# Splitting the closing product and RMS norm of the second output row tile into column pieces

A Trainium2 kernel in Tile, reviewed for correctness before it was run.

## The reference

~~~python
import jax, jax.numpy as jnp
from jax import lax
import numpy as np
D_MODEL = 1024
BATCH = 1
SEQ = 512
DEPTH = 1
ROPE_THETA = 10000.0
NORM_EPS = 1e-6
GN_EPS = 1e-5
RET_HEADS = 4
RET_DK = 64
RET_DV = 128
RET_CHUNK = 128
NSA_HEADS = 8
NSA_KV_HEADS = 2
NSA_DK = 64
NSA_GROUP = NSA_HEADS // NSA_KV_HEADS
CMP_BLOCK = 32
CMP_STRIDE = 16
CMP_HID = 256
SLC_BLOCK = 64
SLC_TOPK = 16
SLC_LOCAL = 2
WINDOW = 512
NSA_QBLOCK = 128
SEL_BIG = 1e9
NEG = -1e30
D_RET = RET_HEADS * RET_DV
D_NSA = NSA_HEADS * NSA_DK
D_MIX = D_RET + D_NSA
RET_QK = RET_HEADS * RET_DK
NSA_KV = NSA_KV_HEADS * NSA_DK
NSA_GATES = 3 * NSA_HEADS
SPLITS = [RET_QK, RET_QK, D_RET, D_RET, D_NSA] + [NSA_KV] * 6 + [NSA_GATES]
IN_COLS = sum(SPLITS)
D_FF = 2816
CONV_WIDTH = 3
kernel_name = 'hybrid_retention_nsa_convffn_sandwich'
def rms_norm(x, w):
    xf = x.astype(jnp.float32)
    y = xf * lax.rsqrt(jnp.mean(xf * xf, axis=-1, keepdims=True) + NORM_EPS)
    return (y * w.astype(jnp.float32)).astype(x.dtype)
def rope_angles(pos, dim):
    inv = 1.0 / (ROPE_THETA ** (jnp.arange(0, dim, 2, dtype=jnp.float32) / dim))
    ang = pos.astype(jnp.float32)[:, None] * inv[None, :]
    return jnp.cos(ang), jnp.sin(ang)
def apply_rope(x, cos, sin):
    x1, x2 = jnp.split(x, 2, axis=-1)
    c = cos[:, None, :]
    s = sin[:, None, :]
    return jnp.concatenate([x1 * c - x2 * s, x1 * s + x2 * c], axis=-1)
def masked_softmax(s, mask):
    s = jnp.where(mask, s, NEG)
    m = jnp.max(s, axis=-1, keepdims=True)
    e = jnp.where(mask, jnp.exp(s - m), 0.0)
    return e / jnp.maximum(jnp.sum(e, axis=-1, keepdims=True), 1e-30)
def retention(q, k, v, g, gn_w, cos, sin):
    f32 = jnp.float32
    B, S = q.shape[0], q.shape[1]
    H, C = RET_HEADS, RET_CHUNK
    N = S // C
    q = apply_rope(q.astype(f32), cos, sin)
    k = apply_rope(k.astype(f32), cos, sin) * (RET_DK ** -0.5)
    v = v.astype(f32).reshape(B, S, H, RET_DV)
    qc = q.reshape(B, N, C, H, RET_DK).transpose(0, 3, 1, 2, 4)
    kc = k.reshape(B, N, C, H, RET_DK).transpose(0, 3, 1, 2, 4)
    vc = v.reshape(B, N, C, H, RET_DV).transpose(0, 3, 1, 2, 4)
    log_gamma = jnp.log(1.0 - 2.0 ** (-5.0 - jnp.arange(H, dtype=f32)))
    i = jnp.arange(C, dtype=f32)
    diff = i[:, None] - i[None, :]
    decay = jnp.where(diff >= 0, jnp.exp(log_gamma[:, None, None] * jnp.maximum(diff, 0.0)), 0.0)
    scores = jnp.einsum('bhnid,bhnjd->bhnij', qc, kc) * decay[None, :, None]
    o_inner = jnp.einsum('bhnij,bhnje->bhnie', scores, vc)
    zeta = jnp.exp(log_gamma[:, None] * (C - 1.0 - i)[None, :])
    xi = jnp.exp(log_gamma[:, None] * (i + 1.0)[None, :])
    kv = jnp.einsum('bhnjd,bhnje->bhnde', kc * zeta[None, :, None, :, None], vc)
    chunk_decay = jnp.exp(log_gamma * C)[None, :, None, None]
    def step(state, kv_n):
        return state * chunk_decay + kv_n, state
    _, prev = lax.scan(step, jnp.zeros((B, H, RET_DK, RET_DV), f32), kv.transpose(2, 0, 1, 3, 4))
    prev = prev.transpose(1, 2, 0, 3, 4)
    o_cross = jnp.einsum('bhnid,bhnde->bhnie', qc, prev) * xi[None, :, None, :, None]
    o = (o_inner + o_cross).transpose(0, 2, 3, 1, 4).reshape(B, S, H, RET_DV)
    mu = jnp.mean(o, axis=-1, keepdims=True)
    var = jnp.mean(jnp.square(o - mu), axis=-1, keepdims=True)
    o = ((o - mu) * lax.rsqrt(var + GN_EPS)).reshape(B, S, D_RET) * gn_w.astype(f32)
    return jax.nn.silu(g.astype(f32)) * o
def compress(kv, pos_emb, w1, w2):
    B, S, G, D = kv.shape
    n_cmp = (S - CMP_BLOCK) // CMP_STRIDE + 1
    idx = (np.arange(n_cmp)[:, None] * CMP_STRIDE + np.arange(CMP_BLOCK)[None, :]).astype(np.int32)
    blocks = kv[:, idx] + pos_emb.astype(jnp.float32)[None, None, :, None, :]
    flat = blocks.transpose(0, 1, 3, 2, 4).reshape(B, n_cmp, G, CMP_BLOCK * D)
    hid = jax.nn.gelu(flat @ w1.astype(jnp.float32))
    return hid @ w2.astype(jnp.float32)
def nsa(q, k_cmp, v_cmp, k_slc, v_slc, k_win, v_win, gate_logits,
        cmp_k_pos, cmp_k_w1, cmp_k_w2, cmp_v_pos, cmp_v_w1, cmp_v_w2, cos, sin):
    f32 = jnp.float32
    B, S = q.shape[0], q.shape[1]
    G, R, D, QB = NSA_KV_HEADS, NSA_GROUP, NSA_DK, NSA_QBLOCK
    q = apply_rope(q.astype(f32), cos, sin) * (D ** -0.5)
    kc = compress(k_cmp.astype(f32), cmp_k_pos, cmp_k_w1, cmp_k_w2)
    vc = compress(v_cmp.astype(f32), cmp_v_pos, cmp_v_w1, cmp_v_w2)
    n_cmp = kc.shape[1]
    cmp_start = np.arange(n_cmp) * CMP_STRIDE
    cmp_end = (cmp_start + CMP_BLOCK - 1).astype(np.int32)
    ccos, csin = rope_angles(jnp.asarray(cmp_end), D)
    kc = apply_rope(kc, ccos, csin)
    ks = apply_rope(k_slc.astype(f32), cos, sin)
    kw = apply_rope(k_win.astype(f32), cos, sin)
    n_slc = S // SLC_BLOCK
    topk = min(SLC_TOPK, n_slc)
    slc_start = np.arange(n_slc) * SLC_BLOCK
    overlap = ((cmp_start[:, None] < slc_start[None, :] + SLC_BLOCK)
               & (cmp_start[:, None] + CMP_BLOCK > slc_start[None, :])).astype(np.float32)
    qg = q.reshape(B, S, G, R, D).transpose(0, 2, 3, 1, 4)
    kc_g = kc.transpose(0, 2, 1, 3)
    vc_g = vc.transpose(0, 2, 1, 3)
    ks_blk = ks.reshape(B, n_slc, SLC_BLOCK, G, D).transpose(0, 3, 1, 2, 4)
    vs_blk = v_slc.astype(f32).reshape(B, n_slc, SLC_BLOCK, G, D).transpose(0, 3, 1, 2, 4)
    pad = ((0, 0), (0, 0), (WINDOW, 0), (0, 0))
    kw_pad = jnp.pad(kw.transpose(0, 2, 1, 3), pad)
    vw_pad = jnp.pad(v_win.astype(f32).transpose(0, 2, 1, 3), pad)
    nqb = S // QB
    q_blocks = qg.reshape(B, G, R, nqb, QB, D).transpose(3, 0, 1, 2, 4, 5)
    bi = jnp.arange(B)[:, None, None, None]
    gi = jnp.arange(G)[None, :, None, None]
    jsl = jnp.arange(n_slc, dtype=jnp.int32)
    def block_fn(args):
        qb, blk = args
        t = blk * QB + jnp.arange(QB, dtype=jnp.int32)
        valid_c = jnp.asarray(cmp_end)[None, :] <= t[:, None]
        p_cmp = masked_softmax(jnp.einsum('bgrtd,bgnd->bgrtn', qb, kc_g), valid_c)
        o_cmp = jnp.einsum('bgrtn,bgnd->bgrtd', p_cmp, vc_g)
        imp = jnp.einsum('bgrtn,nj->bgtj', p_cmp, overlap)
        qblk = t // SLC_BLOCK
        blk_valid = jsl[None, :] <= qblk[:, None]
        forced = (jsl[None, :] == 0) | (blk_valid & (jsl[None, :] > qblk[:, None] - SLC_LOCAL))
        score = jnp.where(forced, SEL_BIG, jnp.where(blk_valid, imp, -SEL_BIG))
        _, sel = lax.top_k(score, topk)
        kg = ks_blk[bi, gi, sel]
        vg = vs_blk[bi, gi, sel]
        tok = sel[..., None] * SLC_BLOCK + jnp.arange(SLC_BLOCK, dtype=jnp.int32)
        smask = (tok <= t[None, None, :, None, None]).reshape(B, G, 1, QB, topk * SLC_BLOCK)
        s_slc = jnp.einsum('bgrtd,bgtksd->bgrtks', qb, kg).reshape(B, G, R, QB, topk * SLC_BLOCK)
        p_slc = masked_softmax(s_slc, smask).reshape(B, G, R, QB, topk, SLC_BLOCK)
        o_slc = jnp.einsum('bgrtks,bgtksd->bgrtd', p_slc, vg)
        kwb = lax.dynamic_slice_in_dim(kw_pad, blk * QB, WINDOW + QB, axis=2)
        vwb = lax.dynamic_slice_in_dim(vw_pad, blk * QB, WINDOW + QB, axis=2)
        kpos = blk * QB - WINDOW + jnp.arange(WINDOW + QB, dtype=jnp.int32)
        wmask = (kpos[None, :] <= t[:, None]) & (kpos[None, :] > t[:, None] - WINDOW) & (kpos[None, :] >= 0)
        p_win = masked_softmax(jnp.einsum('bgrtd,bgsd->bgrts', qb, kwb), wmask)
        o_win = jnp.einsum('bgrts,bgsd->bgrtd', p_win, vwb)
        return o_cmp, o_slc, o_win
    o_cmp, o_slc, o_win = lax.map(block_fn, (q_blocks, jnp.arange(nqb, dtype=jnp.int32)))
    def to_bshd(o):
        return o.transpose(1, 0, 4, 2, 3, 5).reshape(B, S, NSA_HEADS, D)
    gates = jax.nn.sigmoid(gate_logits.astype(f32)).reshape(B, S, 3, NSA_HEADS)[..., None]
    out = gates[:, :, 0] * to_bshd(o_cmp) + gates[:, :, 1] * to_bshd(o_slc) + gates[:, :, 2] * to_bshd(o_win)
    return out.reshape(B, S, D_NSA)
def conv_ffn(x, w_up, conv_w, w_down):
    u = x @ w_up
    c = u.shape[-1]
    u = lax.conv_general_dilated(u, conv_w[:, None, :].astype(u.dtype), window_strides=(1,),
                                 padding=[(CONV_WIDTH - 1, 0)],
                                 dimension_numbers=('NWC', 'WIO', 'NWC'),
                                 feature_group_count=c)
    gate, val = jnp.split(u, 2, axis=-1)
    return (jax.nn.gelu(gate) * val) @ w_down
def setup_inputs(seed: int = 0) -> dict:
    key = jax.random.key(seed)
    ks = jax.random.split(key, 20)
    L = DEPTH
    def nrm(k, shape, scale):
        return jax.random.normal(k, shape, jnp.float32) * scale
    def gain(k, shape):
        return 1.0 + 0.02 * jax.random.normal(k, shape, jnp.float32)
    return {
        'x': nrm(ks[0], (BATCH, SEQ, D_MODEL), 1.0),
        'norm_mix_pre': gain(ks[1], (L, D_MODEL)),
        'w_in': nrm(ks[2], (L, D_MODEL, IN_COLS), D_MODEL ** -0.5),
        'ret_gn_w': gain(ks[3], (L, D_RET)),
        'cmp_k_pos': nrm(ks[4], (L, CMP_BLOCK, NSA_DK), 0.02),
        'cmp_k_w1': nrm(ks[5], (L, CMP_BLOCK * NSA_DK, CMP_HID), (CMP_BLOCK * NSA_DK) ** -0.5),
        'cmp_k_w2': nrm(ks[6], (L, CMP_HID, NSA_DK), CMP_HID ** -0.5),
        'cmp_v_pos': nrm(ks[7], (L, CMP_BLOCK, NSA_DK), 0.02),
        'cmp_v_w1': nrm(ks[8], (L, CMP_BLOCK * NSA_DK, CMP_HID), (CMP_BLOCK * NSA_DK) ** -0.5),
        'cmp_v_w2': nrm(ks[9], (L, CMP_HID, NSA_DK), CMP_HID ** -0.5),
        'w_out': nrm(ks[10], (L, D_MIX, D_MODEL), D_MIX ** -0.5),
        'norm_mix_post': gain(ks[11], (L, D_MODEL)),
        'norm_ffn_pre': gain(ks[12], (L, D_MODEL)),
        'ffn_w_up': nrm(ks[13], (L, D_MODEL, 2 * D_FF), D_MODEL ** -0.5),
        'ffn_conv': nrm(ks[14], (L, CONV_WIDTH, 2 * D_FF), CONV_WIDTH ** -0.5),
        'ffn_w_down': nrm(ks[15], (L, D_FF, D_MODEL), D_FF ** -0.5),
        'norm_ffn_post': gain(ks[16], (L, D_MODEL)),
    }
def reference(x, norm_mix_pre, w_in, ret_gn_w, cmp_k_pos, cmp_k_w1, cmp_k_w2,
              cmp_v_pos, cmp_v_w1, cmp_v_w2, w_out, norm_mix_post, norm_ffn_pre,
              ffn_w_up, ffn_conv, ffn_w_down, norm_ffn_post):
    B, S, _ = x.shape
    cos, sin = rope_angles(jnp.arange(S, dtype=jnp.int32), NSA_DK)
    split_at = [int(v) for v in np.cumsum(SPLITS)[:-1]]
    for l in range(DEPTH):
        h = rms_norm(x, norm_mix_pre[l])
        proj = h @ w_in[l]
        (rq, rk, rv, rg, nq, kcm, vcm, ksl, vsl, kwn, vwn, ng) = jnp.split(proj, split_at, axis=-1)
        y_ret = retention(rq.reshape(B, S, RET_HEADS, RET_DK), rk.reshape(B, S, RET_HEADS, RET_DK),
                          rv, rg, ret_gn_w[l], cos, sin)
        kv = lambda a: a.reshape(B, S, NSA_KV_HEADS, NSA_DK)
        y_nsa = nsa(nq.reshape(B, S, NSA_HEADS, NSA_DK), kv(kcm), kv(vcm), kv(ksl), kv(vsl), kv(kwn), kv(vwn), ng,
                    cmp_k_pos[l], cmp_k_w1[l], cmp_k_w2[l], cmp_v_pos[l], cmp_v_w1[l], cmp_v_w2[l], cos, sin)
        mix = jnp.concatenate([y_ret, y_nsa], axis=-1).astype(x.dtype) @ w_out[l]
        x = x + rms_norm(mix, norm_mix_post[l])
        h = rms_norm(x, norm_ffn_pre[l])
        x = x + rms_norm(conv_ffn(h, ffn_w_up[l], ffn_conv[l], ffn_w_down[l]), norm_ffn_post[l])
    return x
_drawn_inputs = setup_inputs
def setup_inputs(seed=0):
    import zlib
    import numpy as np
    out = dict(_drawn_inputs(seed))
    spreads = {}
    factors = {'ret_gn_w': 3.929,
     'cmp_k_pos': 64.0,
     'cmp_v_pos': 6.579,
     'norm_mix_post': 3.439,
     'norm_ffn_pre': 3.483,
     'norm_ffn_post': 17.482}
    for name, (base, spread) in spreads.items():
        noise = np.random.default_rng([zlib.crc32(name.encode()), seed]).standard_normal(out[name].shape)
        drawn = base * np.exp(spread * noise) if base else spread * noise
        out[name] = __import__('jax').numpy.asarray(drawn.astype(out[name].dtype))
    for name, factor in factors.items():
        out[name] = (out[name] * factor).astype(out[name].dtype)
    return out
~~~

## The kernel before

This version passed the check below.

Parts that the change does not touch are left out, as marked.

~~~python
from contextlib import ExitStack
import numpy as np
import concourse.bacc as bacc
import concourse.bass as bass
import concourse.tile as tile
from concourse import mybir
F32 = mybir.dt.float32
F32R = mybir.dt.float32r
AF = mybir.ActivationFunctionType
ALU = mybir.AluOpType
AX = mybir.AxisListType
P = 128
NC = 32
D = 1024
S = 512
NT = 4
KT = 8
NF = 2816 // P
NEG = -1e30
RH = 4
GELU_C = 0.7978845608028654
ORDER = (1, 2, 3, 0)
FILL = (17.3, 16.1, 17.8, 15.1, 5)
SCALE = "ADP"
EAGER = 200.0
ENGS = (0, 1, 1, 0)
SLACK = 20.0
SLOPE = 0
# ... lines 29 to 43 left out
def _constants():
# ... lines 45 to 65 left out
    cc, cs = _rope_tables(np.tile(end, 4), 64)
# ... lines 67 to 70 left out
def _layout(inp):
# ... lines 72 to 100 left out
    pos = np.stack([np.tile(f(f"cmp_{kv}_pos")[0].reshape(2, 16, 64).transpose(2, 0, 1), (2, 1, 1)) for kv in "kv"], 2)
# ... lines 102 to 109 left out
PE, ACT, DVE, POOL, SP = "tensor", "scalar", "vector", "gpsimd", "sync"
WAIT = {PE: (0, 197, 197, 197, 100), ACT: (275, 34, 142, 195, 100), DVE: (210, 150, 127, 160, 100),
        POOL: (205, 61, 60, 95, 100), SP: (160, 160, 160, 160, 0)}
WAIT = {a: dict(zip((PE, ACT, DVE, POOL, SP), w)) for a, w in WAIT.items()}
HAM = 3413.0
OUTS = ("out", "accum_out", "ap")
def size(ap):
    return int(np.prod([n for _, n in ap.ap[1:]]))
class _Op:
    __slots__ = ("idx", "alts", "rank", "deps", "nwait", "users", "news", "tiles", "start", "end", "eng", "ready", "gelu", "floor", "load", "port", "late")
class _Plan:
    def __init__(self, nc):
# ... lines 122 to 129 left out
    def tile(self, pool, shape, dt, name, tag, bufs):
        t = pool.tile(shape, dt, name=name, tag=tag, bufs=bufs)
# ... lines 132 to 353 left out
def _body(ctx, tc, io, out, soff, coff):
    nc = tc.nc
    cp = ctx.enter_context(tc.tile_pool(name="cp", bufs=1))
    st = ctx.enter_context(tc.tile_pool(name="st", bufs=4))
    gp = ctx.enter_context(tc.tile_pool(name="gp", bufs=1))
    pp = ctx.enter_context(tc.tile_pool(name="pp", bufs=1, space=bass.MemoryType.PSUM))
# ... lines 360 to 368 left out
    def s4(shape, dt=F32, n="s"):
        return plan.tile(gp, shape, dt, nm(n), "s4", 12)
    def av(shape, dt=F32, n="a"):
        return plan.tile(gp, shape, dt, nm(n), "av", 4)
    def vv(shape, dt=F32, n="v"):
        return plan.tile(gp, shape, dt, nm(n), "vv", 2)
    def k8(shape, dt=F32, n="k"):
        return plan.tile(gp, shape, dt, nm(n), "k8", 5)
    def s2(shape, dt=F32, n="t"):
        return plan.tile(gp, shape, dt, nm(n), "s2", 6)
    def f2(shape, dt=F32, n="t"):
        return plan.tile(gp, shape, dt, nm(n), "f2", 6)
    def pt(shape, dt=F32, n="P"):
        return plan.tile(gp, shape, dt, nm(n), "P", 8)
    def small(shape, dt=F32, n="ce"):
        return plan.tile(gp, shape, dt, nm(n), "ce", 4)
    def tiny(shape, n="y"):
        return plan.tile(gp, shape, F32, nm(n), "tiny", 16)
    def keep(shape, dt=F32, n="c"):
        n = nm(n)
        return plan.tile(cp, shape, dt, n, n, 1)
    def acc(n="acc"):
        return plan.tile(pp, [P, 512], F32, nm(n), "acc", 4)
    def mps(n="m"):
        return plan.tile(pp, [P, 512], F32, nm(n), "m", 3)
    def pvps(n="pv"):
        return plan.tile(pp, [P, 512], F32, nm(n), "pv", 1)
    def copy(o, i, scale=None, engs="A"):
        k = {} if scale is None else {"scale": scale}
        alts = {}
# ... lines 399 to 411 left out
    def loadw(src, a, b, wide=False, raw=None, queues=(sync, sync), pieces=1):
        raw = raw or plan.tile(st, [P, a, b], F32, nm("raw"), "raw", 2)
# ... lines 414 to 419 left out
        return raw, plan.tile(st, [P, a, b], F32R, nm("wh"), "wh", 4), plan.tile(st, [P, a, b], F32R, nm("wl"), "wl", 4)
    def castw(src, a, b, wide=False, spare=False):
# ... lines 422 to 424 left out
        elif spare:
            wh, wl = (plan.tile(st, [P, a, b], F32R, nm(n), "raw", 2) for n in ("wh", "wl"))
        else:
            wh, wl = (plan.tile(st, [P, a, b], F32R, nm(n), n, 4) for n in ("wh", "wl"))
# ... lines 429 to 431 left out
        return wh, wl
    def splitw(w, q=slice(None), eng=dve, hi="A"):
        raw, wh, wl = w
        copy(wh[:, q], raw[:, q], engs=hi)
# ... lines 436 to 477 left out
    gnw = keep([P, 512], F32, "gnw")
    def rsqrt(o, var, n):
        pool.tensor_tensor(o, var, mhalf[:, :n], op=ALU.pow)
    ss = keep([P, 4], F32, "ss")
# ... lines 482 to 496 left out
    def mm3(o, ah, al, bh, bl, start, stop, **k):
        pe.matmul(o, ah, bh, start=start, stop=False, **k)
        pe.matmul(o, ah, bl, start=False, stop=False, **k)
        pe.matmul(o, al, bh, start=False, stop=stop, **k)
    class Chunk:
        def __init__(self, src, lh, ll, ncols, evac, first=0):
# ... lines 503 to 505 left out
        def part(self, js, pre=None):
            if 0 < plan.rank <= 20 and js[0] >= self.first:
                W = {j: castw(self.src[j], 2, self.n, spare=j == 0) for j in js}
            else:
                W = {j: pre or nextw(self.src[j], 2, self.n, eng=dve if plan.rank else dve_pool) for j in js}
# ... lines 511 to 514 left out
            for j, a, t in order:
                wh, wl = W[j]
                ts = slice(t * P, (t + 1) * P)
                mm3(self.acc[t][:, :self.n], self.lh[j][:, a, ts], self.ll[j][:, a, ts], wh[:, a, :], wl[:, a, :],
                    j == 0 and a == 0, j == 3 and a == 1)
                if j == 3 and a == 1:
                    self.evac(t, self.acc[t])
        def run(self):
            for j in range(4):
                self.part([j])
    def rope(o, xr, nh, t, outdup=False, split=None, eng=dve):
        temp = f2
        ct = ropeC[:, t, :].unsqueeze(1)
# ... lines 528 to 536 left out
        elif split:
            for i, o in enumerate(split):
                eng.tensor_tensor(o.rearrange("p (h d) -> p h d", h=4), a[:, 4 * i:4 * i + 4, :],
                                  b[:, 4 * i:4 * i + 4, :], op=ALU.add)
# ... lines 541 to 550 left out
    G = []
    def ev_rg(t, a):
        g = G[0][:, t, :]
        th = f2([P, 512], n="th")
        act.activation(th, a, AF.Tanh, scale=hrstd[:, t:t + 1])
        copy(g, a, scale=hrstd[:, t:t + 1])
        dve.scalar_tensor_tensor(g, th, 1.0, g, op0=ALU.add, op1=ALU.mult)
        dve_pool.tensor_tensor(g, g, gnw, op=ALU.mult)
    KH, KL = k8([P, 2, 2, NC + S], F32R, "KH"), k8([P, 2, 2, NC + S], F32R, "KL")
    TC = [k8([P, 16, 2, 2, 32], F32R, "Tc") for _ in range(2)]
# ... lines 561 to 564 left out
    def ev_k(t, a):
        xr = pt([P, 4, 64], n="xr")
        copy(xr, a[:, 0:256].rearrange("p (h d) -> p h d", h=4), scale=rstd[:, t:t + 1])
        kc = pt([P, 256], n="kc")
        copy(kc, a[:, 256:512], scale=rstd[:, t:t + 1])
        kbuf[t] = xr, kc
    def post_k(t):
        ts = slice(t * P, (t + 1) * P)
        xr, kc = kbuf[t]
        kd = f2([P, 4, 2, 64], n="kd")
        rope(kd, xr, 4, t, outdup=True, eng=ROPEK)
        m = transpose4(mps, lambda q: kd[:, q, :, :].rearrange("p a d -> p (a d)"))
        kh, kl = (k.rearrange("p b g k -> p (b g) k")[:, :, NC + t * P:NC + t * P + P] for k in (KH, KL))
# ... lines 578 to 580 left out
        U = f2([P, 2, 2, 16, 8], n="U")
# ... lines 582 to 586 left out
        for kv in range(2):
            for half in range(2):
# ... lines 589 to 591 left out
                n1 = 8 * t + 8 - half
                r = slice(64 * half, 64 * half + 64)
                for g in range(2):
                    src = U[64 * g:64 * g + 64, half, kv, :, u0:8]
# ... lines 596 to 598 left out
    VV = [vv([P, 2, 4, 2, 64], F32R, "VV") for _ in range(2)]
    igates = keep([P, NT, 3, 8], F32, "igates")
    def ev_v(t, a):
        av = a[:, 0:256].rearrange("p (h d) -> p h d", h=4)
        v = VV[t // 2][:, t % 2]
        copy(v[:, :, 0, :], av, scale=rstd[:, t:t + 1])
        dve.scalar_tensor_tensor(v[:, :, 1, :], av, rstd[:, t:t + 1], f(v[:, :, 0, :]), op0=ALU.mult, op1=ALU.subtract)
        g = igates[:, t].rearrange("p a b -> p (a b)")
        act.activation(g, a[:, 256:280], AF.Exp, scale=nrstd[:, t:t + 1])
        dve.tensor_scalar(g, g, 1.0, None, op0=ALU.add)
    TQ = [av([P, 4, 2, P], F32R, "TQ") for _ in range(NT)]
    def ev_nq(t, a):
        xr = pt([P, 8, 64], n="xr")
        copy(xr, a.rearrange("p (h d) -> p h d", h=8), scale=rstd[:, t:t + 1])
        qbuf[t] = xr
    def post_nq(t):
# ... lines 615 to 617 left out
        for e in range(2):
            r = slice(64 * e, 64 * e + 64)
            z = slice(64 - 64 * e, 128 - 64 * e)
            copy(TQ[t][r, :, e, :], m[r])
            dve.tensor_tensor(TQ[t][z, :, e, :], m[r], f(TQ[t][r, :, e, :]), op=ALU.subtract)
    KC = keep([P, 2, 2, NC], F32R, "KC")
    VC = keep([P, 2, 2, 64], F32R, "VC")
    cbank = []
    def compress_mm(kv, j4):
# ... lines 627 to 630 left out
        for jj in range(4):
            j = 4 * j4 + jj
            lhs = TC[kv][:, j].rearrange("p a g n -> p (a g n)")
            pe.matmul(a, lhs, wh[:, jj, :], start=j == 0, stop=False)
            pe.matmul(a, lhs, wl[:, jj, :], start=False, stop=j == 15)
    def compress():
        tmp = f2([64, 512], n="ctmp")
        hid = f2([64, 512], n="hid")
        u = f2([64, 512], n="cu")
        for kv in range(2):
            c = slice(256 * kv, 256 * kv + 256)
            copy(tmp[:, c], cbank[kv][64:128, 0:256])
            dve.tensor_tensor(hid[:, c], cbank[kv][0:64, 0:256], tmp[:, c], op=ALU.add)
        dve.tensor_tensor(u, hid, hid, op=ALU.mult)
        dve.tensor_scalar(u, u, 0.044715, 1.0, op0=ALU.mult, op1=ALU.add)
        dve.tensor_tensor(u, u, hid, op=ALU.mult)
        act.activation(u, u, AF.Tanh, scale=GELU_C)
        dve.scalar_tensor_tensor(hid, u, 1.0, hid, op0=ALU.add, op1=ALU.mult)
        m = mps("hT")
# ... lines 650 to 669 left out
        ra, rb = small([64, 64], n="ra"), small([64, 64], n="rb")
        cc, cs = C("Cc"), C("Sc")
        dve.tensor_tensor(ra, o[0:64, 0:64], cc[0:64], op=ALU.mult)
        dve.tensor_tensor(rb[:, 0:32], o[0:64, 32:64], cs[0:64, 0:32], op=ALU.mult)
        dve.tensor_tensor(rb[:, 32:64], o[0:64, 0:32], cs[0:64, 32:64], op=ALU.mult)
        kd = small([64, 2, 64], n="kcdup")
        dve.tensor_tensor(kd, ra.unsqueeze(1).to_broadcast([64, 2, 64]),
# ... lines 677 to 684 left out
        dve.tensor_tensor(KC[:, :, 1, :], src, f(KC[:, :, 0, :]), op=ALU.subtract)
        for a, k in enumerate((KH, KL)):
            copy(k[:, :, :, 0:NC], f(KC[:, :, a, :]).unsqueeze(1).to_broadcast([P, 2, 2, NC]), engs="ADP")
    y32 = [s4([P, 2, S], n="y32") for _ in range(2)]
# ... lines 689 to 691 left out
    class Unit:
        def __init__(self, g, qb):
            self.g, self.qb, self.N = g, qb, P * (qb + 1)
            self.qts = [TQ[qb][:, 2 * g + h // 2, h % 2, :] for h in range(4)]
            self.sums, self.rr, self.nmx = tiny([P, 12], "sums"), tiny([P, 12], "rr"), tiny([P, 8], "nmx")
            self.gt = igates[:, qb, :, 4 * g:4 * g + 4]
            self.Ps, self.pv, self.e = [None, None], None, None
        def gate(self, b):
            s = slice(4 * b, 4 * b + 4)
            r = self.rr[:, s]
            dve.scalar_tensor_tensor(r, self.sums[:, s], 1e-30, self.gt[:, b, :], op0=ALU.max, op1=ALU.mult)
            dve.reciprocal(r, r)
        def scores(self, m, h, bs, k0):
            for k, (start, stop) in ((KH, (True, False)), (KL, (False, True))):
                pe.matmul(m, self.qts[h], k[:, bs, self.g, k0:NC + self.N], start=start, stop=stop)
        def weights(self, b, h, m, p):
            c = 4 * b + h
            dve.tensor_tensor_reduce(p, m, mask[:, S - self.N:], scale=-0.125, scalar=3e38,
                                     op0=ALU.add, op1=ALU.min, accum_out=self.nmx[:, c:c + 1])
            act.activation(p, p, AF.Exp, bias=self.nmx[:, c:c + 1], scale=-1.0, accum_out=self.sums[:, 4 + c:5 + c])
            self.Ps[b].append(p)
        def weigh(self, b):
            self.gate(b + 1)
            for i, p in enumerate(self.Ps[b]):
                sc = self.rr[:, 4 * (b + 1) + i:4 * (b + 1) + i + 1]
                copy(p, p, scale=sc, engs=SCALE)
        def soft(self, b):
            N, qb = self.N, self.qb
            if qb == 0:
                if b == 0:
                    self.Ps = [[], []]
                    for h in range(4):
                        m = mps("s")[:, :2 * (NC + N)].rearrange("p (b k) -> p b k", b=2)
                        pg = pt([P, 2, N], n="P")
                        self.scores(m, h, slice(0, 2), 0)
                        self.cmask(m[:, 1, 0:NC], h)
                        for c in range(2):
# ... lines 729 to 745 left out
        def out(self, b):
# ... lines 747 to 755 left out
            def pvmm(kb):
                ph, pl = parts[kb]
                v = VV[kb // 2][:, kb % 2, 2 * b + self.g].rearrange("p a d -> p (a d)")
                last = b == 1 and kb == self.qb
                pe.matmul(self.pv, v, ph.rearrange("p a b -> p (a b)"), start=b == 0 and kb == 0, stop=False)
                pe.matmul(self.pv, v, pl.rearrange("p a b -> p (a b)"), start=False, stop=last)
            for kb in range(self.qb + 1):
                trans(kb)
# ... lines 764 to 770 left out
        def csoft(self):
            g, qb = self.g, self.qb
            if qb == 3:
                m = mps("cs")[:, 0:8 * NC].rearrange("p (h a n) -> p h a n", h=4, a=2)
                for h in range(4):
                    pe.matmul(m[:, h], self.qts[h], KC[:, g], start=True, stop=True)
                self.e = small([P, 4, NC])
                dve.tensor_tensor(self.e, m[:, :, 0, :], cadd[:, qb, :].unsqueeze(1).to_broadcast([P, 4, NC]), op=ALU.add)
                dve.tensor_tensor(self.e, m[:, :, 1, :], self.e, op=ALU.add)
            e = self.e
            mx = tiny([P, 4], "cmx")
            dve.tensor_reduce(mx, e, axis=AX.X, op=ALU.max)
            dve.tensor_tensor(e, e, mx.unsqueeze(2).to_broadcast([P, 4, 32]), op=ALU.subtract)
            act.activation(e, e, AF.Exp, scale=0.125)
            dve.tensor_tensor(e, e, cmul[:, qb, :].unsqueeze(1).to_broadcast([P, 4, 32]), op=ALU.mult)
            dve.tensor_reduce(self.sums[:, 0:4], e, axis=AX.X, op=ALU.add)
            self.gate(0)
            dve.tensor_tensor(e, e, self.rr[:, 0:4].unsqueeze(2).to_broadcast([P, 4, 32]), op=ALU.mult)
        def cout(self):
# ... lines 790 to 795 left out
            for c in (ch, cl):
                cb = s2([P, 4, P], F32R, "cb")
                pool.tensor_tensor(cb, c.unsqueeze(1).to_broadcast([P, 4, P]),
                                   C("hsel").unsqueeze(2).to_broadcast([P, 4, P]), op=ALU.mult)
                pe.matmul(self.pv, vc, cb.rearrange("p h t -> p (h t)"), start=False, stop=False)
        def finish(self):
            g, ts = self.g, slice(self.qb * P, self.qb * P + P)
            lo = s2([64, 512], n="pvl")
            copy(lo, self.pv[64:128, :])
            for q in range(2):
                dve.tensor_tensor(y32[g][64 * q:64 * q + 64, :, ts],
                                  self.pv[0:64, 256 * q:256 * q + 256].rearrange("p (a b) -> p a b", a=2),
                                  lo[:, 256 * q:256 * q + 256].rearrange("p (a b) -> p a b", a=2), op=ALU.add)
# ... lines 809 to 817 left out
    def ev_rqk(t, a):
        xr = f2([P, 8, 64], n="xr")
        copy(xr[:, 0:4, :], a[:, 0:256].rearrange("p (h d) -> p h d", h=4), scale=rstd[:, t:t + 1])
        dve.tensor_tensor(xr[:, 4:8, :], a[:, 256:512].rearrange("p (h d) -> p h d", h=4),
                          ksr[:, t, :].unsqueeze(2).to_broadcast([P, 4, 64]), op=ALU.mult)
        kn, qn = RN[0][:, t, :], f2([P, 256], n="rqn")
        rope(xr, xr, 8, t, split=(qn, kn), eng=dve_pool)
        def later():
            m = transpose4(acc, lambda q: (qn, kn)[q // 2][:, (q % 2) * P:(q % 2 + 1) * P])
            copy(RQ[0][:, t], m[:, 0:2, :])
            for q in range(2):
                r = slice(64 * q, 64 * q + 64)
                copy(RK[0][r, t, :, q, :], m[r, 2:4, :])
        rdefer.append(later)
    def ev_rv(t, a):
        copy(RV[0][:, t, :], a, scale=rstd[:, t:t + 1])
    yh, yl = [], []
    def y_alloc():
# ... lines 836 to 838 left out
    RB = mps
    ST = keep([P, 2, 2, P], F32, "ST")
    pool.memset(ST, 0.0)
    gC = C("gC")
    def ret_a(t):
        rq, rk, rv = RQ[0][:, t], RK[0][:, t], RV[0][:, t, :]
        m = RB("rs").rearrange("p (h i) -> p h i", h=4)
        for h in range(4):
            pe.matmul(m[:, h, :], rk[:, h // 2, h % 2, :], rq[:, h // 2, :], start=True, stop=True)
        sT = f2([P, 4, P], n="sT")
        dve.tensor_tensor(sT, m, C("rmask").unsqueeze(1).to_broadcast([P, 4, P]), op=ALU.mult)
        o = RB("ro").rearrange("p (h e) -> p h e", h=4)
        for h in range(4):
            pe.matmul(o[:, h, :], sT[:, h, :], rv[:, h * P:(h + 1) * P], start=True, stop=t == 0)
            if t > 0:
                pe.matmul(o[:, h, :], rq[:, h // 2, :], ST[:, h // 2, h % 2, :], start=False, stop=True)
        if t < 3:
            kvp = (RB if t == 0 else pvps)("kv").rearrange("p (a b e) -> p a b e", a=2, b=2)
            for p in range(2):
                pe.matmul(kvp[:, p].rearrange("p b e -> p (b e)"), RN[0][:, t, p * P:(p + 1) * P],
                          rv[:, 256 * p:256 * p + 256], start=True, stop=True)
            for q in range(2):
                r = slice(64 * q, 64 * q + 64)
                if t > 0:
                    dve.tensor_tensor(ST[r, :, q, :], kvp[r, :, q, :], ST[r, :, q, :], op=ALU.add)
                else:
                    dve.tensor_copy(ST[r, :, q, :], kvp[r, :, q, :])
            for p in range(2):
                dve.tensor_scalar(ST[:, p], ST[:, p], gC[:, p:p + 1], None, op0=ALU.mult)
        bs, mv = tiny([P, 4, 6], "bs"), tiny([P, 4, 2], "mv")
        for h in range(4):
            dve.bn_stats(bs[:, h, :], o[:, h, :])
            dve.bn_aggr(mv[:, h, :], bs[:, h, :])
        rs = tiny([P, 4], "rs")
        dve.tensor_tensor(rs, mv[:, :, 1], C("xi2"), op=ALU.mult)
        dve.tensor_scalar(rs, rs, 1e-5, None, op0=ALU.add)
        rsqrt(rs, rs, 4)
        pool.tensor_tensor(rs, rs, C("xi"), op=ALU.mult)
        yn = rv.rearrange("p (h e) -> p h e", h=4)
        nb = tiny([P, 4], "nb")
        dve.scalar_tensor_tensor(nb, mv[:, :, 0], -1.0, rs, op0=ALU.mult, op1=ALU.mult)
        for h in range(4):
            act.activation(yn[:, h, :], o[:, h, :], AF.Identity, scale=rs[:, h:h + 1], bias=nb[:, h:h + 1])
    def ret_b(t):
        ts = slice(t * P, (t + 1) * P)
        g = G[0][:, t, :]
        dve_pool.tensor_tensor(g, g, RV[0][:, t, :], op=ALU.mult)
        m = transpose4(mps, lambda q: g[:, q * P:(q + 1) * P])
        for p in range(2):
            hi, lo = yh[2 + p][:, :, ts], yl[2 + p][:, :, ts]
            copy(hi, m[:, 2 * p:2 * p + 2, :])
            dve.tensor_tensor(lo, m[:, 2 * p:2 * p + 2, :], f(hi), op=ALU.subtract)
    def y_nsa(g, qb):
        ts = slice(qb * P, qb * P + P)
        copy(yh[g][:, :, ts], y32[g][:, :, ts])
        dve_pool.tensor_tensor(yl[g][:, :, ts], y32[g][:, :, ts], f(yh[g][:, :, ts]), op=ALU.subtract)
    mix = []
    sm2 = keep([P, NT, 2], F32, "sm2")
    def ev_wo0(t, a):
        mix.append(av([P, D], n="mix"))
        dve.tensor_tensor(mix[t][:, 0:512], a, wpost[:, 0:512], op=ALU.mult)
        act.activation(junk, a, AF.Square, accum_out=sm2[:, t, 0:1])
    ck = Chunk(io["w_k"], xh, xl, 512, ev_k)
    load_x(0)
    w0 = loadw(io["w_k"][0], 2, 512, queues=(act, sync), pieces=2)
    load_x(1)
    w1 = loadw(io["w_k"][1], 2, 512)
    for a in range(2):
        splitw(w0, slice(a, a + 1), hi="DA"[a])
        split_x(0, (a,))
    load_x(2)
# ... lines 910 to 918 left out
    for t in range(NT):
        xnat.append(av([P, D], n="xnat"))
        sync.dma_start(xnat[t], io["x"][t * P:(t + 1) * P, :])
    sync.dma_start(cn, io["consts"])
    sync.dma_start(sm, io["small"])
    sync.dma_start(gnw, io["gnw"].to_broadcast([P, 512]))
    plan.floor = None
    split_x(3)
# ... lines 927 to 947 left out
    steps = [(u, b) for u in units for b in range(2)]
    for i, ((u, b), (w, c)) in enumerate(zip(steps + [(None, 0)], [(None, 0)] + steps)):
        plan.rank = 10 + i * SLOPE
        if u:
# ... lines 952 to 978 left out
    wpost = s4([P, D], n="wpost")
    sync.dma_start(wpost, io["bcast"][0:1, :].to_broadcast([P, D]))
    c0 = Chunk(io["wo0"], yh, yl, 512, ev_wo0)
    c0.part([0])
    c0.part([1])
    c0.part([2, 3])
    wpre = s4([P, D], n="wpre")
    sync.dma_start(wpre, io["bcast"][1:2, :].to_broadcast([P, D]))
    def rawtile(shape=(P, 2, 512)):
        return plan.tile(st, list(shape), F32, nm("raw"), "raw", 2)
    def rows(src, a, b):
        return [[x[:, k, :] for k in range(a)] for x in nextw(src, a, b, eng=dve)]
    def rows2(src, a, b, alloc):
        raw, n = rawtile((P, a, b)), a // 2
        sync.dma_start(raw, src)
        parts = [], []
        for q in range(2):
# ... lines 996 to 1003 left out
    HT = S // 2
# ... lines 1005 to 1008 left out
    def wo1(t):
        ts = slice(t * P, (t + 1) * P)
        a = acc("wo1")
        for j in range(4):
            for b in range(2):
                mm3(a, yh[j][:, b, ts], yl[j][:, b, ts], w1p[j][0][b], w1p[j][1][b],
                    j == 0 and b == 0, j == 3 and b == 1)
        act.activation(junk, a, AF.Square, accum_out=sm2[:, t, 1:2])
        r = tiny([P, 6], "r1")
        dve.tensor_tensor(r[:, 0:1], sm2[:, t, 0:1], sm2[:, t, 1:2], op=ALU.add)
        dve.tensor_scalar(r[:, 0:1], r[:, 0:1], 1.0 / D, 1e-6, op0=ALU.mult, op1=ALU.add)
        rsqrt(r[:, 1:2], r[:, 0:1], 1)
        xr = (vv if t < 2 else s4)([P, D], n="xres")
        sync.dma_start(xr, io["x"][ts, :])
        dve.tensor_tensor(mix[t][:, 512:1024], a, wpost[:, 512:1024], op=ALU.mult)
        for c in range(2):
            cs = slice(512 * c, 512 * c + 512)
            dve.scalar_tensor_tensor(mix[t][:, cs], mix[t][:, cs], r[:, 1:2], xr[:, cs], op0=ALU.mult, op1=ALU.add)
            act.activation(xr[:, cs], mix[t][:, cs], AF.Square, accum_out=r[:, 4 + c:5 + c])
        spills.append(sync.dma_start(io["x2"][ts, :], mix[t]))
        dve.tensor_tensor(r[:, 2:3], r[:, 4:5], r[:, 5:6], op=ALU.add)
        dve.tensor_scalar(r[:, 2:3], r[:, 2:3], 1.0 / D, 1e-6, op0=ALU.mult, op1=ALU.add)
        rsqrt(r[:, 3:4], r[:, 2:3], 1)
        for c in range(2):
            cs = slice(512 * c, 512 * c + 512)
            dve.scalar_tensor_tensor(xr[:, cs], mix[t][:, cs], r[:, 3:4], wpre[:, cs], op0=ALU.mult, op1=ALU.mult)
        hns[t] = xr
    hb = [[s2([P, 2, HT], n="hb") for _ in range(2)] for _ in range(2)]
    t13 = []
    def h2(t):
        ts = slice(t * P, (t + 1) * P)
        rs = slice(t % 2 * P, t % 2 * P + P)
        if t == 2:
            t13.extend(vv([P, 4, HT], n="T") for _ in range(2))
        for q in range(2):
            m = transpose4(mps, lambda k: hns[t][:, (4 * q + k) * P:(4 * q + k + 1) * P])
            copy(h2h[q][:, :, ts], m)
            dve.tensor_tensor(h2l[q][:, :, ts], m, f(h2h[q][:, :, ts]), op=ALU.subtract)
            if t < 2:
                for a in range(2):
# ... lines 1049 to 1051 left out
            else:
                for a in range(2):
                    k = slice(2 * a, 2 * a + 2)
                    dve.tensor_tensor(t13[0][:, k, rs], m[:, k, :], hb[0][a][:, :, rs], op=ALU.subtract)
                copy(t13[1][:, :, rs], m)
    cw = M("cw").rearrange("p (c w) -> p c w", w=3)
    acts = [(s4 if j < 9 else vv if j < 10 else av)([P, 2, S], n="act") for j in range(NF // 2)]
    def up(a, w, c0, c1):
        wh, wl = w
        for k in range(KT):
            bh, bl = h2h[k // 4][:, k % 4, c0:c1], h2l[k // 4][:, k % 4, c0:c1]
            pe.matmul(a[:, c0:c1], wh[k], bh, start=k == 0, stop=False)
            pe.matmul(a[:, c0:c1], wh[k], bl, start=False, stop=False)
            pe.matmul(a[:, c0:c1], wl[k], bh, start=False, stop=k == KT - 1)
    def conv(a, i):
        v = pt([P, S], n="v")
        copy(v, a, scale=cw[:, i, 2:3])
        dve.scalar_tensor_tensor(v[:, 1:], a[:, :S - 1], cw[:, i, 1:2], v[:, 1:], op0=ALU.mult, op1=ALU.add)
        dve.scalar_tensor_tensor(v[:, 2:], a[:, :S - 2], cw[:, i, 0:1], v[:, 2:], op0=ALU.mult, op1=ALU.add)
        return v
    def glu(i, ag, av):
        g = conv(ag, i)
        act.activation(g, g, AF.Gelu_apprx_tanh)
        v = conv(av, NF + i)
        (dve_pool if i >= PL else dve).tensor_tensor(acts[i // 2][:, i % 2, :], g, v, op=ALU.mult)
        if i % 2:
            act_sums(i // 2)
    NP = NF // 2
    PL = 2
# ... lines 1081 to 1091 left out
    def blk(pool, tag, bufs, dt=F32R):
        return plan.tile(pool, [P, 2, 4, P], dt, nm("b"), tag, bufs)
    def loads(i):
# ... lines 1095 to 1097 left out
        a11, a12, s1, s3 = a[:, 0], a[:, 1], s13[:, 0], s13[:, 1]
        sync.dma_start(a11, g[:, 0:4])
        sync.dma_start(s1, v[:, 0:4])
        sync.dma_start(a12, g[:, 4:8])
        pool.dma_start(s1, v[:, 4:8], accum_op=ALU.add)
        copy(s3, a11, scale=-1.0)
        pool.dma_start(s3, v[:, 0:4], accum_op=ALU.add)
        pool.dma_start(w["4"][:, 1], v[:, 4:8])
        copy(w["4"][:, 0], f(w["4"][:, 1]), scale=-1.0)
        pool.dma_start(w["4"][:, 0], v[:, 4:8], accum_op=ALU.add)
        return a11, a12, s1, s3, w
# ... lines 1109 to 1118 left out
    def strassen(i, w):
        G, X = acc("G"), mps("X")
        u, p5 = pt([P, 2, HT], n="u"), pt([P, HT], n="p5")
        def prod(n):
            o = {"2": G[:, 0:HT], "5": G[:, HT:], "3": G[:, HT:]}.get(n, X[:, 0:HT])
            bh, bl = MV[n]
            for k in range(4):
                wl, wh = (w[n][:, p, k, :] for p in range(2))
                pe.matmul(o, wh, bh[:, k], start=k == 0 and n in "125", stop=False, skip_group_check=True)
                pe.matmul(o, wh, bl[:, k], start=False, stop=False, skip_group_check=True)
                pe.matmul(o, wl, bh[:, k], start=False, stop=k == 3, skip_group_check=True)
        prod("1")
        copy(u[:, 0], X[:, 0:HT])
# ... lines 1132 to 1151 left out
    MV = {n: (h2h[q][:, :, c:c + HT], h2l[q][:, :, c:c + HT]) for n, q, c in (("1", 0, 0), ("2", 1, 0), ("3", 1, HT))}
    for a in range(2):
        k = slice(2 * a, 2 * a + 2)
        dve.tensor_tensor(hb[0][a], hb[0][a], t13[1][:, k], op=ALU.subtract)
    for a in range(2):
# ... lines 1157 to 1163 left out
    for n, src in (("5", [t13[0]]), ("6", hb[0]), ("7", [t13[1]]), ("4", hb[1])):
# ... lines 1165 to 1169 left out
        w = 4 // len(src)
        for a, x in enumerate(src):
            k = slice(a * w, a * w + w)
            copy(h[:, k], x)
            dve.tensor_tensor(l[:, k], x, f(h[:, k]), op=ALU.subtract)
# ... lines 1175 to 1187 left out
    LATE = 800
# ... lines 1189 to 1202 left out
    TAIL = 3
    FIN = 1
    PLAIN = 1
# ... lines 1206 to 1210 left out
    def t3_load(j):
        t, o = room[j]
        t3 = t[:, o + 1]
        sync.dma_start(t3, wrow(j, 0)[:, 1])
        copy(t3, t3, scale=-1.0)
        pool.dma_start(t3, wrow(j, 1)[:, 1], accum_op=ALU.add)
    def wtile(n):
        return tuple(plan.tile(st, [P, 2, 512], F32R, nm(m), m, 4) for m in ("wh", "wl"))
    def product(o, a, b, tt, start, stop, **k):
        (ah, al), (bh, bl) = a, b
        ts = slice(tt * P, tt * P + P)
        mm3(o, ah[:, ts], al[:, ts], bh, bl, start, stop, **k)
    def wrow(j, odd):
        return io["wdn"][2 * j + odd].rearrange("p a (b c) -> p (a b) c", b=2)
    def t_sums(j):
        we = rawtile()
        plan.floor = sync.dma_start(we, wrow(j, 0))
        if PLAIN <= j + 1 < NP:
            t3_load(j + 1)
        plan.floor = None
        t, o = room[j]
        t2, t3 = t[:, o], t[:, o + 1]
        if j < PLAIN:
            wo = rawtile()
            sync.dma_start(wo[:, 1], wrow(j, 1)[:, 1])
            dve.tensor_tensor(t3, wo[:, 1], we[:, 1], op=ALU.subtract)
        dve.tensor_tensor(we[:, 1], we[:, 1], we[:, 0], op=ALU.subtract)
        dve.tensor_tensor(t2, t3, we[:, 0], op=ALU.add)
        t2s[j] = t2
        x, y = wtile("x"), wtile("y")
        split(we, *x)
        split(t[:, o:o + 2], *y)
        return x, y
    for j in range(NP):
        t_home(j)
    DA = {n: [t("d") for t in ts] for n, ts in (("1", (acc, acc)), ("5", (acc, acc)), ("6", (mps, mps)), ("7", (mps, pvps)))}
    for j in range(NP):
        x, y = t_sums(j)
        u = uv[0] if j == 0 else u_parts(j)
        v = uv[1] if j == 0 else v_parts(j)
        jobs = {"1": (u, 0, x, 0), "5": (v, 0, x, 1), "6": (v, 1, y, 0), "7": (u, 1, y, 1)}
        for n in "1567" if j < NP - 1 else "1675":
            l, li, r, ri = jobs[n]
            for tt in range(2):
                product(DA[n][tt], [q[:, li] for q in l], [q[:, ri] for q in r], tt, j == 0, j == NP - 1)
    base = {}
    for tt in range(2):
        b = k8([P, 4, 512], n="base")
        x1, u3, u4, c22 = (b[:, q] for q in range(4))
        copy(x1, DA["1"][tt])
        dve.tensor_tensor(u4, DA["6"][tt], x1, op=ALU.add)
        dve.tensor_tensor(u3, DA["7"][tt], u4, op=ALU.add)
        dve.tensor_tensor(c22, DA["5"][tt], u3, op=ALU.add)
        dve.tensor_tensor(DA["5"][tt], DA["5"][tt], u4, op=ALU.add)
        base[tt], base[2 + tt] = (DA["1"][tt], DA["5"][tt]), (u3, c22)
    E = {"4": [mps("d") for _ in range(2)], "2": DA["1"], "3": DA["5"]}
    def norm(t, parts, o=None):
        o = o or base[t]
        ts = slice(t * P, (t + 1) * P)
        s = tiny([P, 4], "fs")
        for c, e in enumerate(parts):
            b = base[t][c]
            if e is not None:
                dve.tensor_tensor(b, e, b, op=ALU.add)
            act.activation(junk, b, AF.Square, scale=D ** -0.5, accum_out=s[:, c:c + 1])
        dve.scalar_tensor_tensor(s[:, 2:3], s[:, 0:1], 1e-6, s[:, 1:2], op0=ALU.add, op1=ALU.add)
        rsqrt(s[:, 3:4], s[:, 2:3], 1)
        plan.rank = 22
        for c in range(2):
            dve.tensor_tensor(o[c], base[t][c], wfin[:, c * 512:c * 512 + 512], op=ALU.mult)
        plan.rank = 21
        for c in range(2):
            cs = slice(c * 512, c * 512 + 512)
            dve.scalar_tensor_tensor(o[c], o[c], s[:, 3:4], x2[t][:, cs], op0=ALU.mult, op1=ALU.add)
            sync.dma_start(out[ts, cs], o[c])
        plan.rank = 20
    def t_last(j):
        copy(t2s[j], t2s[j], scale=-1.0)
        return pool.dma_start(t2s[j], wrow(j, 1)[:, 0], accum_op=ALU.add)
    lasts = [t_last(j) for j in range(2)]
    for j in range(NP):
        if j + 2 < NP:
            lasts.append(t_last(j + 2))
        t = plan.tile(st, [P, 2, 512], F32R, nm("t"), ("wh", "wl")[j % 2], 4)
        split(t2s[j], t[:, 0], t[:, 1])
        a22 = pt([P, 2, HT], F32R, "a")
        split(acts[j][:, 1, HT:], a22[:, 0], a22[:, 1])
        for tt in range(2):
            product(E["4"][tt], (a22[:, 0], a22[:, 1]), (t[:, 0], t[:, 1]), tt, j == 0, j == NP - 1)
    ends = []
    x2 = [None] * NT
    wfin = s4([P, D], n="wfin")
    def last_loads():
        sync.dma_start(wfin, io["bcast"][2:3, :].to_broadcast([P, D]))
        for t in (2, 3, 0, 1):
            x2[t] = (vv, av, s4, s4)[t]([P, D], n="x2")
            sync.dma_start(x2[t], io["x2"][t * P:(t + 1) * P, :]).deps[spills[t].idx] = False
    pair = k8([P, 2, 2, 512], n="late")
    outs = k8([P, 2, 2, 512], n="o")
    late = [pair[:, 0], pair[:, 1], s4([P, 2, 512], n="late")]
    for j in range(NP):
        wo = rawtile() if j < NP - TAIL else late[j - NP + TAIL]
        load = sync.dma_start(wo, wrow(j, 1))
        if j == FIN:
            plan.floor = load
            last_loads()
            plan.floor = None
        dve.tensor_tensor(sm_s[j][:, 1], acts[j][:, 1, 0:HT], sm_s[j][:, 1], op=ALU.subtract)
        z = wtile("z") if j < NP - TAIL else part2(s4, [P, 2, 512], "z")
        split(wo, *z)
        a12, a4 = pt([P, 2, HT], F32R, "a"), pt([P, 2, HT], F32R, "a")
        split(acts[j][:, 1, 0:HT], a12[:, 0], a12[:, 1])
        split(sm_s[j][:, 1], a4[:, 0], a4[:, 1])
        jobs = {n: ((a[:, 0], a[:, 1]), [q[:, i] for q in z]) for n, a, i in (("2", a12, 0), ("3", a4, 1))}
        ends.append(jobs)
        if j < NP - TAIL:
            for n in "23":
                for tt in range(2):
                    product(E[n][tt], *jobs[n], tt, False, False, skip_group_check=True)
        if j == FIN:
            for tt in range(2):
                norm(2 + tt, (E["4"][tt], None))
    def end(n, tt):
        for j in range(NP - TAIL, NP):
            product(E[n][tt], *ends[j][n], tt, False, j == NP - 1, skip_group_check=True)
    for tt in range(2):
        end("2", tt)
        end("3", tt)
        norm(tt, (None, None), [outs[:, tt, c] for c in range(2)])
    plan.emit(tc)
def kernel(**inputs):
    from concourse.bass_utils import run_bass_kernel_spmd
    arrays, soff, coff = _layout(inputs)
    nc = bacc.Bacc("TRN2", target_bir_lowering=False, num_devices=1, dynamic_dma_scratch_size=8192)
    io = {k: nc.dram_tensor(k, v.shape, F32, kind="ExternalInput").ap() for k, v in arrays.items()}
    io["x2"] = nc.dram_tensor("x2_dram", (S, D), F32, kind="Internal").ap()
    out = nc.dram_tensor("out_0_dram", (S, D), F32, kind="ExternalOutput").ap()
    with tile.TileContext(nc) as tc, ExitStack() as ctx:
        _body(ctx, tc, io, out, soff, coff)
    r = run_bass_kernel_spmd(nc, [arrays], core_ids=[0])
    return r.results[0]["out_0_dram"].reshape(1, S, D)
~~~

## The change

The last row tile to finish (`tt == 1`) gets its own tail, `last_norm`, so that less work is left after the final matmul. The "3" product is closed in two halves of 256 columns. After each piece ScalarE sums the squares, VectorE applies `wfin`, and the running sum of squares is folded in column by column. The residual add and the stores then go out in three pieces over the sync and act queues.

~~~diff
--- before.py
+++ after.py
@@ -1263,8 +1263,24 @@
         dve.tensor_tensor(c22, DA["5"][tt], u3, op=ALU.add)
         dve.tensor_tensor(DA["5"][tt], DA["5"][tt], u4, op=ALU.add)
         base[tt], base[2 + tt] = (DA["1"][tt], DA["5"][tt]), (u3, c22)
     E = {"4": [mps("d") for _ in range(2)], "2": DA["1"], "3": DA["5"]}
+    def last_norm(t, o):
+        ts = slice(t * P, (t + 1) * P)
+        s = tiny([P, 6], "fs")
+        cols = ((0, 0, 512), (1, 0, 256), (1, 256, 512))
+        for i, (c, a, b) in enumerate(cols):
+            end("23"[c], t, slice(a, b))
+            act.activation(junk[:, a:b], base[t][c][:, a:b], AF.Square, scale=D ** -0.5, accum_out=s[:, i:i + 1])
+            dve.tensor_tensor(o[c][:, a:b], base[t][c][:, a:b], wfin[:, c * 512 + a:c * 512 + b], op=ALU.mult)
+            if i:
+                dve.scalar_tensor_tensor(s[:, 2 + i:3 + i], s[:, 2 + i if i > 1 else 0:3 + i if i > 1 else 1],
+                                         1e-6 if i == 1 else 0.0, s[:, i:i + 1], op0=ALU.add, op1=ALU.add)
+        rsqrt(s[:, 5:6], s[:, 4:5], 1)
+        for i, (c, a, b) in enumerate(cols):
+            cs = slice(c * 512 + a, c * 512 + b)
+            dve.scalar_tensor_tensor(o[c][:, a:b], o[c][:, a:b], s[:, 5:6], x2[t][:, cs], op0=ALU.mult, op1=ALU.add)
+            (sync, act, sync)[i].dma_start(out[ts, cs], o[c][:, a:b])
     def norm(t, parts, o=None):
         o = o or base[t]
         ts = slice(t * P, (t + 1) * P)
         s = tiny([P, 4], "fs")
@@ -1329,15 +1345,20 @@
                     product(E[n][tt], *jobs[n], tt, False, False, skip_group_check=True)
         if j == FIN:
             for tt in range(2):
                 norm(2 + tt, (E["4"][tt], None))
-    def end(n, tt):
+    def end(n, tt, cs=slice(0, 512)):
         for j in range(NP - TAIL, NP):
-            product(E[n][tt], *ends[j][n], tt, False, j == NP - 1, skip_group_check=True)
+            a, b = ends[j][n]
+            product(E[n][tt][:, cs], a, [x[:, cs] for x in b], tt, False, j == NP - 1, skip_group_check=True)
     for tt in range(2):
-        end("2", tt)
-        end("3", tt)
-        norm(tt, (None, None), [outs[:, tt, c] for c in range(2)])
+        o = [outs[:, tt, c] for c in range(2)]
+        if tt:
+            last_norm(tt, o)
+        else:
+            end("2", tt)
+            end("3", tt)
+            norm(tt, (None, None), o)
     plan.emit(tc)
 def kernel(**inputs):
     from concourse.bass_utils import run_bass_kernel_spmd
     arrays, soff, coff = _layout(inputs)
~~~

## The check

The check is the build for the chip, then a run in the instruction-level simulator with its race detector on. The run must end, and the outputs must be finite and agree with the reference within bounds. The ways it can end:

A. it passes
B. a data race: two accesses to the same memory (SBUF, PSUM or DRAM) that nothing orders, a PSUM bank conflict among them
C. a semaphore race: a wait that different increments can meet, or an increment or clear that is not ordered with a wait and can change what the wait sees
D. deadlock or hang: instructions wait on each other for ever, whether the build finds the cycle, the simulator stops, or the run times out
E. NaN or inf turns up in an output or on the way
F. wrong values: finite, but they differ from the reference by more than the check allows
G. a read of memory that was never written or still holds another tile's data, or an access out of bounds
H. the build refuses the kernel: no space, an operand or instruction that the hardware rules do not allow, or a check of the builder such as low-precision accumulation
I. the chip stops the program with an error

## The review, before the run

**Statistic tile `s` in `last_norm` (least trust).** `s = tiny([P, 6], "fs")` is a new tile. Its writers, trip by trip:

- i=0: the Square activation writes column 0. `if i:` skips the fold.
- i=1: the activation writes column 1. The fold's output is `s[:, 2 + i:3 + i]`, column 3. Its in0 slice takes the `else` arms, 0:1. So column 3 = (s0 + 1e-6) + s1, as wanted.
- i=2: the activation writes column 2. The output is `s[:, 4:5]`. The in0 expression `2 + i if i > 1 else 0:3 + i if i > 1 else 1` gives 4:5, the same column as the output. The running sum is in column 3, that is `1 + i:2 + i`.

The third trip therefore computes s4 = (s4 + 0.0) + s2. No earlier instruction writes column 4 of this tile, and nothing ever reads column 3. `rsqrt(s[:, 5:6], s[:, 4:5], 1)` then takes the bad column and scales all of row tile 1.

**What those bytes hold.** Tag `tiny` has 16 slots. The eight (g, qb) units take `sums`, `rr` and `nmx` (24 tiles). The four `ret_a` calls take `bs`, `mv`, `rs` and `nb` (16 more), and `wo1` and `norm` follow. The slots have changed hands several times. Most of these tiles are wider than four columns: `sums[:, 4 + c:5 + c]` and `r[:, 4 + c:5 + c]` both write column 4. The slot given to the new `s` almost certainly carries an older tile's bytes there, and the simulator refuses that read. If the column had never been written, it would be NaN fill. No memset of `s` closes this. An in-place operand does not initialise itself.

**PSUM bank of `DA["5"][1]`.** ScalarE and VectorE read columns 0:256 while TensorE still has columns 256:512 of the same bank to write. The Trainium skill's PSUM page says that disjoint columns of one bank and quadrant still collide. Tile orders same-bank accesses within one tensor, so the second `end` waits or the reads do. This may cost the hoped-for overlap, but it is not a race.

**Accumulation.** `end` keeps `start=False` on every matmul, so no written-bits are cleared between the halves. The bits on all 512 columns were set by the earlier "5" products. VectorE's rewrite of `DA["5"]` leaves them set. Each half receives its three late j terms exactly once, and `stop` falls on the last j with `skip_group_check=True`.

**Shapes in `end`.** `E[n][tt][:, cs]` and `[x[:, cs] for x in b]` are both 512 or 256 wide. The stationary slices still come from `ts` inside `product`. The default `cs` leaves tile 0 unchanged.

**Names.** `end`, `x2` and `wfin` are closures bound before `last_norm` is called. `act.dma_start` has a precedent in `queues=(act, sync)`.

**Product and store indices.** `"23"[c]` matches `base[1] = (DA["1"][1], DA["5"][1])`. The `wfin`, `x2` and `out` columns `c*512 + a : c*512 + b` tile 0:1024 once. `o[c]` is fully written before the residual add. The three stores cover disjoint DRAM columns.

**Numerics otherwise.** `scale=D ** -0.5` makes each accumulator a share of the mean square, and eps is added once at i=1. With column 3 as in0 the result would match `norm`. As written, even finite stale data would drop the first 768 columns' share and the eps.

**Hang.** There is no new slot pressure. In-place operands on small tiles already occur, for example `rsqrt(rs, rs, 4)`.

Chances: A 2%, B 1%, C 0.5%, D 1%, E 7%, F 3%, G 84%, H 1%, I 0.5%.

Forecast: G.

## The result

The version read memory that it had not written, or went out of bounds.

~~~text
RuntimeError: Attempt to read data for sbuf tensor fs_1250_1316 (id: 1014) accessed memory that's potentially conflicting with
  - rr_206_272 (line 131, 
~~~

## The repair

A later version passed the same check. Against the failing version:

~~~diff
--- before.py
+++ after.py
@@ -1267,20 +1267,19 @@
     def last_norm(t, o):
         ts = slice(t * P, (t + 1) * P)
         s = tiny([P, 6], "fs")
         cols = ((0, 0, 512), (1, 0, 256), (1, 256, 512))
         for i, (c, a, b) in enumerate(cols):
             end("23"[c], t, slice(a, b))
             act.activation(junk[:, a:b], base[t][c][:, a:b], AF.Square, scale=D ** -0.5, accum_out=s[:, i:i + 1])
             dve.tensor_tensor(o[c][:, a:b], base[t][c][:, a:b], wfin[:, c * 512 + a:c * 512 + b], op=ALU.mult)
             if i:
-                dve.scalar_tensor_tensor(s[:, 2 + i:3 + i], s[:, 2 + i if i > 1 else 0:3 + i if i > 1 else 1],
-                                         1e-6 if i == 1 else 0.0, s[:, i:i + 1], op0=ALU.add, op1=ALU.add)
+                dve.scalar_tensor_tensor(s[:, 2 + i:3 + i], s[:, 3 * i - 3:3 * i - 2], (0.0, 1e-6, 0.0)[i], s[:, i:i + 1], op0=ALU.add, op1=ALU.add)
         rsqrt(s[:, 5:6], s[:, 4:5], 1)
         for i, (c, a, b) in enumerate(cols):
             cs = slice(c * 512 + a, c * 512 + b)
             dve.scalar_tensor_tensor(o[c][:, a:b], o[c][:, a:b], s[:, 5:6], x2[t][:, cs], op0=ALU.mult, op1=ALU.add)
             (sync, act, sync)[i].dma_start(out[ts, cs], o[c][:, a:b])
     def norm(t, parts, o=None):
         o = o or base[t]
         ts = slice(t * P, (t + 1) * P)
         s = tiny([P, 4], "fs")
~~~

## Why

**The lines at fault.** `last_norm` takes a new tile, `s = tiny([P, 6], "fs")`, and builds the sum of squares along its columns. The fold writes `s[:, 2 + i:3 + i]` and takes its first operand from `s[:, 2 + i if i > 1 else 0:3 + i if i > 1 else 1]`.

Counted out over the trips:

- i=0: the Square activation writes column 0 through `accum_out=s[:, i:i + 1]`. `if i:` skips the fold.
- i=1: the activation writes column 1. The fold computes s3 = (s0 + 1e-6) + s1.
- i=2: the activation writes column 2. The output is 4:5 and the first operand is also 4:5, so the fold computes s4 = (s4 + 0.0) + s2.

The running sum sits in column 3 and is never read. Column 4 is read before anything has written it for this tile. Dependency tracking cannot help, because this tile has no earlier writer of column 4 to wait for.

**How the message comes about.** All `tiny` tiles share 16 slots under one tag. The new `fs` tile therefore takes bytes that earlier tiles used. The tool reports a read for `fs_1250_1316` that touches memory "potentially conflicting with" `rr_206_272`. The unit's `rr` is `tiny([P, 12], "rr")`, and `gate(1)` writes its columns 4 to 7 through `s = slice(4 * b, 4 * b + 4)`. Float column 4 of the new tile is the same offset in the slot. The other user of the name, `norm`'s `tiny([P, 4], "fs")`, writes every column before reading it, and the passing version already had it.

**The repair.** The first operand becomes `s[:, 3 * i - 3:3 * i - 2]`. That is 0:1 at i=1 and 3:4 at i=2, so the last fold computes s4 = (s3 + 0.0) + s2. This is the full mean square plus eps, which `rsqrt(s[:, 5:6], s[:, 4:5], 1)` then uses. It is a cure: every column is now written before it is read, and the sum is the intended one.

Rewriting the constant as `(0.0, 1e-6, 0.0)[i]` changes nothing. It gives 1e-6 at i=1 and 0.0 at i=2, as before, and i=0 never reaches the fold. The column-sliced `end`, the 256-wide products, the reads of half a PSUM bank and the three stores are the same in the failing and the repaired version. Since the repaired version passes, they had no part in this failure.

**What the evidence does not settle.** The message is cut off and names neither the reading instruction nor the column. It also does not show whether further tiles would be listed after `rr_206_272`, or how often the slot changed hands between `rr` and `fs`. That the i=2 fold is the reader follows from the code, and from the repair changing only that statement.

## On a chip

It would do harm: from the code, the chip would add whatever the slot held in column 4 to the last 256 columns' share only. That drops the eps and the share of the first 768 columns, so the normed term in output rows 128 to 255 would be scaled wrongly, with no error to be expected. This rests on the code alone and was not run on a chip.

## The review in hindsight

The review was right in both cause and letter. The deciding step was to evaluate the conditional slice for each i and set it beside the output slice: "gives 4:5, the same column as the output". It then asked who had written column 4 of this tile and found nobody.

The review expected the slots to have been used before, and the message bears that out by naming an earlier `tiny` tile. The examples of earlier writers of column 4 were `sums` and `r`, while the tool named `rr`, whose columns 4 to 7 come from `gate(1)`. The slot count also left out `cmx`, which `csoft` takes as well. Neither point affects the conclusion.

The PSUM, accumulation and store checks that it closed as safe are borne out by the repaired version, which keeps those lines and passes.

## What to carry to other kernels

When a reduction is split into a chain of partial sums in columns of one small tile, write out the output column and both operand columns for every trip. Each operand must be a column that an earlier instruction wrote for this tile, in this trip or a previous one, and the last partial must be the one the consumer reads. A conditional inside a slice bound deserves this most, since one wrong index turns "previous partial" into "my own output". In a pool whose slots rotate, such a column can hold an earlier tile's data.
